# A change to a kernel

A Trainium2 kernel in raw Bass. Each change is traced through the code before it is run; then its result is given, and at the end why.

## The inputs

From the reference program:

~~~python
D_MODEL = 1024
BATCH = 1
SEQ = 512
DEPTH = 2
DEC_BATCH = 8
DEC_SEQ = 1
PAST_LEN = 2048
PAGE_SIZE = 128
N_A_LAYERS = DEPTH // 2
N_B_LAYERS = DEPTH - N_A_LAYERS
GROUP_CH = 16
N_GROUPS = D_MODEL // GROUP_CH
STATE_P = 64
DT_MIN = 0.001
DT_MAX = 0.1
N_HEADS = 16
HEAD_NOPE = 64
HEAD_ROPE = 32
HEAD_V = 64
KV_RANK = 256
Q_RANK = 384
ROPE_BASE = 10000.0
Q_BLOCK = 128
D_FF = 2816
FFN_RES = 0.5
EPS = 1e-6
NEG_BIG = -1e30
kernel_name = "yoco_s5_mla_macaron_step"
~~~

The reference program's inputs, by name, type and shape:

~~~text
x_prompt: float32 [1, 512, 1024]
x_sample: float32 [8, 1, 1024]
state_s5_re: float32 [1, 8, 64, 64]
state_s5_im: float32 [1, 8, 64, 64]
cache_ckv: float32 [160, 128, 256]
cache_kpe: float32 [160, 128, 32]
page_table: int32 [8, 16]
ffn_norm: float32 [2, 2, 1024]
ffn_w_gate: float32 [2, 2, 1024, 2816]
ffn_w_up: float32 [2, 2, 1024, 2816]
ffn_w_down: float32 [2, 2, 2816, 1024]
mix_norm: float32 [2, 1024]
s5_a_re: float32 [1, 64, 64]
s5_a_im: float32 [1, 64, 64]
s5_log_dt: float32 [1, 64]
s5_b_re: float32 [1, 64, 64, 16]
s5_b_im: float32 [1, 64, 64, 16]
s5_c_re: float32 [1, 64, 16, 64]
s5_c_im: float32 [1, 64, 16, 64]
s5_d: float32 [1, 1024]
s5_w_glu_v: float32 [1, 1024, 1024]
s5_w_glu_g: float32 [1, 1024, 1024]
mla_w_dq: float32 [1, 1024, 384]
mla_q_norm: float32 [1, 384]
mla_w_uq: float32 [1, 384, 16, 96]
mla_qn_norm: float32 [1, 64]
mla_qr_norm: float32 [1, 32]
mla_w_o: float32 [1, 1024, 1024]
kv_in_norm: float32 [1024]
kv_w_dkv: float32 [1024, 288]
kv_c_norm: float32 [256]
kv_kpe_norm: float32 [32]
kv_w_uk: float32 [256, 16, 64]
kv_w_uv: float32 [256, 16, 64]
~~~

## The kernel

This version passes the check below. Parts that the changes do not touch are left out, as marked.

~~~python
import math
from contextlib import ExitStack
import numpy as np
import concourse.bass as bass
from concourse import mybir
F32 = mybir.dt.float32
F32R = mybir.dt.float32r
I32 = mybir.dt.int32
BF16 = mybir.dt.bfloat16
ALU = mybir.AluOpType
ACT = mybir.ActivationFunctionType
AX = mybir.AxisListType
P = 128
# ... lines 14 to 16 left out
NB = 8
TOK = SEQ + NB
# ... lines 19 to 24 left out
NG = 64
GC = 16
NS = 64
L = 8
# ... lines 29 to 31 left out
QP = 4
NPAIR = NG // 2
NH = 16
DN = 64
DR = 32
DQ = DN + DR
DV = 64
R = 256
RT = R // P
QR = 384
QT = QR // P
PAST = 2048
PAGE = 128
# ... lines 45 to 50 stand in the diff
KB = PAST // NQ
NEG = -1e30
G_FFN = [[0, 8], [16, 24]]
G_MIX = [32, 40]
# ... lines 55 to 64 left out
C_GRP, C_ALL = C_COLS, C_COLS + D
S_STEPS = (3, 2, 1, 0)
T_STEPS = ((0, (0,)), (512, (1,)), (896, (2, 3)))
Q_POS = (0, 2, 1, 3)
# ... lines 69 to 74 stand in the diff
TWO_PI = (6.28125, 0.0019350051879882812, 3.01991598e-07)
PI_IN = 3.1415925
def constants():
    c = np.zeros((P, C_ALL), np.float32)
# ... lines 79 to 81 left out
    for m in range(P):
        lo = m % DR < DR // 2
        c[m + DR // 2 if lo else m - DR // 2, C_ROT + m] = -1.0 if lo else 1.0
    c[:, C_BD:C_BD + P] = (q[:, None] // 32) == (q[None, :] // 32)
    inv = (np.float32(10000.0) ** (-np.arange(DR // 2, dtype=np.float32) / np.float32(DR // 2))).astype(np.float32)
    pos = np.concatenate([np.arange(SEQ), np.full(NB, PAST)]).astype(np.float32)
    ang = (pos[None, :] * inv[q % (DR // 2)][:, None]).astype(np.float32)
# ... lines 89 to 95 left out
    for h in range(4):
        c[:, C_INR + 2 * NH - 4 + h] = (q // DR == h) / DR
# ... lines 98 to 102 left out
class Slots:
# ... lines 104 to 111 left out
    def arrived(self, n):
# ... lines 113 to 116 left out
        for _ in range(2 * NF):
            s.add(name, KD)
        for _ in range(2 * KD):
            s.add(name + "d", HF)
    ffn("ffn00")
    for _ in range(2 * KD):
# ... lines 123 to 128 left out
    for _ in range(QT):
        s.add("dq", KD)
    for _ in range(NH // 4):
        s.add("uq", 3 * QT)
    for _ in range(NH // 4):
        s.add("quad", 4 * RT, 2)
    for _ in range(KD):
# ... lines 136 to 138 left out
class Chain:
    def __init__(self, eng, sem):
        self.eng, self.sem, self.n = eng, sem, 0
    def __call__(self, ins):
        self.n = self.n + 1
        ins.then_inc(self.sem, 1)
        self.eng.wait_ge(self.sem, self.n)
def yoco_step(nc, inp, out):
# ... lines 147 to 150 left out
    with ctx:
        def take(scope, *tensors):
            return [scope.enter_context(nc.sbuf_tensor(*t)) for t in tensors]
        def sem(name):
            return ctx.enter_context(nc.semaphore(name))
# ... lines 156 to 165 left out
        raw = take(ctx, *[(f"raw{j}", [P, HF * P], F32) for j in range(2)])
        wh = take(ctx, *[(f"wh{j}", [P, HF * P], F32R) for j in range(2)])
        wl = take(ctx, *[(f"wl{j}", [P, HF * P], F32R) for j in range(2)])
        lpw, fcm, lst, pt = take(ctx, ("lpw", [NG, 2, L, NS], F32), ("fcm", [NG, 2, NS], F32),
                                 ("lst", [P, 2, 4, NPAIR], F32), ("pt", [1, NB * NPG], I32))
        with ExitStack() as s:
            xin, xsin, grow = take(s, ("xin", [P, 4, D], F32), ("xsin", [NB, D], F32),
                                        ("grow", [P, P], F32))
        with ExitStack() as s:
            hh, hl = take(s, ("hh", [P, NF, TOK], F32R), ("hl", [P, NF, TOK], F32R))
        with ExitStack() as s:
            u, xs, bz, cz, s0, sn, lpz, fz = take(
# ... lines 178 to 180 left out
            with ExitStack() as a:
                bnat, be, bp, wb, pr = take(
                    a, ("bnat", [P, 2, NPAIR, GC], F32), ("be", [P, 2, KD, P], F32), ("bp", [P, L, 2, NS], F32),
                    ("wb", [P, 2, L, 2, P], F32), ("pr", [P, 2, L * NS], F32))
            with ExitStack() as c:
                cp, ct, bt, kt, cpt = take(
                    c, ("cp", [P, 2, 2, L * NS], F32), ("ct", [P, 2, L + 1, 2, P], F32), ("bt", [P, 2, 2, P], F32),
                    ("kt", [P, L, P], F32), ("cpt", [P, 2, L * NS], F32))
        with ExitStack() as s:
            kpad, ckf, kpf, kw, cko, cks = take(s, ("kpad", [P, 35, TOK], F32), ("ckf", [P, RT, TOK], F32),
                                                ("kpf", [P, TOK], F32), ("kw", [P, RT + 1, TOK], F32),
                                                ("cko", [P, 4, R + DR], F32), ("cks", [NB, R + DR], F32))
        with ExitStack() as s:
# ... lines 194 to 201 stand in the diff
                        ("qsq", [P, 2, TOK], F32), ("uk", [P, RT, NH * DN], F32), ("ukT", [P, NH // 2, RT, P], F32))
                with ExitStack() as a:
                    qs, kk, vv, pp, pT, maskb, identb, mx, nm, sm, rs = take(
                        a, ("qs", [DQ, 4, SEQ], F32), ("kk", [DQ, 4, SEQ], F32), ("vv", [P, 2, 4, 2 * P], F32), ("pp", [P, 2, 10 * P], F32),
# ... lines 206 to 220 stand in the diff
        def prm(j, n=1):
            src, j = (cT[0:NG].rearrange("p r t -> p (r t)"), j) if j < 16 else (kpT[0:NG, :], j - 16)
            return src[:, j * NS:(j + n) * NS]
        mu = ta[:, :, :].rearrange("p a t -> p (a t)")[:, 0:NBK * 4 * NPAIR].rearrange("p (k w n) -> p k w n", k=NBK, w=4)
        s0r = sn[:, :, :, :].rearrange("p r n b -> p (r n b)").rearrange("p (j m) -> p j m", j=4)
        cpd = rbc[:, 0:L * NS]
        uv = cb[2][:, :, :].rearrange("p g r -> p (g r)")[:, 0:RT * NH * DV].rearrange("p (t m) -> p t m", t=RT)
        pb = ta[:, 0, 0:KB]
        pbT = ta[:, 1, 0:NQ * P].rearrange("p (m q) -> p m q", m=NQ)
        kbT = tb[:, 0, 0:4 * P].rearrange("p (g k) -> p g k", g=4)
        of = sq[:, 0, 0:NH // 2 * NB].rearrange("p (i b) -> p i b", b=NB)
# ... lines 232 to 258 left out
        a_k, a_ke, a_v, a_ve, a_mk, a_s, a_m, a_e, a_p, a_t, a_te, a_to, a_o, a_oh, a_ol, a_kp = (sem("att_" + n) for n in (
            "k", "k_sb", "v", "v_sb", "mask", "s", "max", "exp", "p", "tr", "tr_a", "tr_d", "o", "oh", "ol", "kpe"))
        a_qs = [sem("att_qs0"), sem("att_qs1")]
        d_in, d_kin = [sem(f"dec_in{j}") for j in range(3)], [sem(f"dec_kin{j}") for j in range(3)]
        d_uv, d_pt, d_t, d_ta, d_td, d_s, d_m, d_e, d_pt2, d_pe, d_o, d_oe, d_rt, d_w, d_we, d_ws, d_wp, d_l, d_fin, d_of, d_oh, d_ol = (
            sem("dec_" + n) for n in ("uv", "pt", "tr", "tr_a", "tr_d", "s", "max", "exp", "p_tr", "p_sb", "o", "o_sb", "rows",
# ... lines 265 to 292 left out
        def query_cols(par):
            def part(first, width, at_):
                def of_(buf, as_read=False):
                    rows = buf[par][:, 0:QT * 4 * DQ].rearrange("p (k m) -> p k m", k=QT)
                    if as_read:
                        return rows.rearrange("p k (h d) -> p k h d", d=DQ)[:, :, :, first:first + width]
                    return rows[:, :, at_:at_ + 4 * width].rearrange("p k (h d) -> p k h d", d=width)
                return of_
            def rotary(b):
                def of_(buf, as_read=False):
                    rows = buf[par][:, 0:QT * 4 * DQ].rearrange("p (k m) -> p k m", k=QT)
                    if as_read:
                        return rows.rearrange("p k (a b d) -> p k a b d", a=2, b=2)[:, :, :, b, DN:DQ]
# ... lines 306 to 325 stand in the diff
            if i % 2:
                at_ = (1152, 896, 512, 0)[t]
                return pp[:, h, at_:at_ + w]
            buf, at_ = ((sq, 256), (sq, 0), (tb, 0), (ta, 0))[t]
            return buf[:, h, at_:at_ + w]
        def chunk_scan(own, tt, tmp, lo, hi, done=None):
# ... lines 332 to 334 left out
            def advance(dst, src, k, w):
                both = [tmp[:, i, 0:2 * n * w].rearrange("p (r n b) -> p r n b", r=2, n=n) for i in range(2)]
                for i in range(2):
                    got = tt(both[i], mu[:, k, 2 * i:2 * i + 2, lo:hi].unsqueeze(3).to_broadcast([P, 2, n, w]),
                             src[:, i:i + 1, :, :].to_broadcast([P, 2, n, w]), ALU.mult)
# ... lines 340 to 354 left out
        def _(sp):
            sp.dma_start(xsin[:, :], inp["x_sample"][:, 0, :]).then_inc(x_in[4], 16)
            def load_x(j):
                sp.dma_start(xin[:, :, 256 * j:256 * j + 256],
                             inp["x_prompt"][0].rearrange("(t p) d -> p t d", p=P)[:, :, 256 * j:256 * j + 256]).then_inc(x_in[j], 16)
            def load(n, par, src, nk, width=P):
                if not (isinstance(n, int) and n < 2):
                    sp.wait_ge(w_lo, n - 1)
                sp.dma_start(raw[par][:, 0:nk * width].rearrange("p (k m) -> p k m", m=width), src).then_inc(w_in[par], 16)
# ... lines 364 to 392 left out
            sp.wait_ge(x_upd, UPD["ffn00"] + KD)
            for r, nm_ in enumerate(("re", "im")):
                sp.dma_start(bnat[:, r, :, :], inp[f"s5_b_{nm_}"][0].rearrange("(n h) p c -> (h p) n c", h=2)).then_inc(s_in, 16)
                sp.dma_start(cz[:, r, :, :], inp[f"s5_c_{nm_}"][0].rearrange("(t g) c p -> (g c) t p", g=8)).then_inc(s_in, 16)
# ... lines 397 to 403 left out
            dkv = inp["kv_w_dkv"].rearrange("(k p) f -> p k f", p=P)
            for j in range(RT):
                load(KV + j, (KV + j) % 2, dkv[:, :, j * P:j * P + P], KD)
            sp.wait_ge(w_lo, KV + 1)
            for j in range(4):
                sp.dma_start(raw[(KV + 2) % 2][:, 0:KD * P].rearrange("p (k r m) -> p k r m", k=KD, r=4)[:, :, j, :],
                             dkv[:, :, R:R + DR]).then_inc(w_in[(KV + 2) % 2], 16)
            ffn("ffn10")
            dq = inp["mla_w_dq"][0].rearrange("(k p) f -> p k f", p=P)
            for j in range(QT):
                load(DQ0 + j, (DQ0 + j) % 2, dq[:, :, j * P:j * P + P], KD)
            uq = inp["mla_w_uq"][0].rearrange("(k p) h d -> p k (h d)", p=P)
            for j in range(2):
                load(UQ0 + j, (UQ0 + j) % 2, uq[:, :, j * 4 * DQ:(j + 1) * 4 * DQ], QT, 4 * DQ)
            sp.wait_ge(w_used, DQ0)
            sp.dma_start(uk[:, :, :], inp["kv_w_uk"].rearrange("(t p) h d -> p t (h d)", p=P)).then_inc(l_in, 16)
            for j in range(2, NH // 4):
                load(UQ0 + j, (UQ0 + j) % 2, uq[:, :, j * 4 * DQ:(j + 1) * 4 * DQ], QT, 4 * DQ)
            ukd = inp["kv_w_uk"].rearrange("(t p) h d -> p t (h d)", p=P)
            uvd = inp["kv_w_uv"].rearrange("(t p) h d -> p t (h d)", p=P)
            def load_quad(q):
                n, par = PR0 + q, (PR0 + q) % 2
                sp.wait_ge(w_lo, n - 1)
                for o, src in ((0, ukd), (2 * RT, uvd)):
                    sp.dma_start(raw[par][:, o * P:(o + 2 * RT) * P].rearrange("p (t m) -> p t m", t=RT),
                                 src[:, :, 2 * q * P:2 * (q + 1) * P]).then_inc(w_in[par], 16)
            wo = inp["mla_w_o"][0].rearrange("(k p) f -> p k f", p=P)
            load_quad(0)
            load_quad(1)
            def query_rows(i):
                for h in range(2):
# ... lines 435 to 440 stand in the diff
            sp.wait_ge(q_n, NQT)
            sp.wait_ge(q_rdy, NH // 4)
            query_rows(0)
            query_rows(1)
            for i in range(2, NH // 2):
                if i % 2 == 0 and i // 2 + 1 < NH // 4:
                    load_quad(i // 2 + 1)
                elif i % 2 == 0:
                    load(WO0, WO0 % 2, wo[:, :, 0:P], KD)
# ... lines 450 to 457 stand in the diff
            sp.dma_start(uv[:, :, :], uvd).then_inc(d_uv, 16)
            with sp.Fori(1, KD // 2) as i:
                for j in range(2):
                    load(i * 2 + (WO0 + j), (WO0 + j) % 2, wo[:, :, bass.ds((i * 2 + j) * P, P)], KD)
            ffn("ffn11")
            sp.wait_ge(y_sb, KD // 2)
            sp.dma_start(out[0][0].rearrange("(t p) d -> p t d", p=P)[:, :, 0:512], yo[:, :, 0:512]).then_inc(y_out, 16)
            sp.dma_start(out[1][:, 0, 0:512], yso[:, 0:512]).then_inc(y_out, 16)
            sp.wait_ge(y_sb, KD)
            sp.dma_start(out[0][0].rearrange("(t p) d -> p t d", p=P)[:, :, 512:1024], yo[:, :, 512:1024]).then_inc(y_out, 16)
            sp.dma_start(out[1][:, 0, 512:1024], yso[:, 512:1024]).then_inc(y_out, 16)
            sp.wait_ge(y_out, 64)
            sp.wait_ge(k_out, 64)
            sp.wait_ge(s_fo, 96)
        @block.scalar
        def _(act):
            own = Chain(act, ach)
            run = nc.scalar.activation
            act.dma_start(cst[:, 0:P], inp["consts"][:, 0:P]).then_inc(id_in, 16)
            act.dma_start(cst[:, P:C_COS], inp["consts"][:, P:C_COS]).then_inc(c_in, 16)
            act.dma_start(cst[:, C_ST:C_COLS], inp["consts"][:, C_ST:C_COLS]).then_inc(c_in, 16)
            act.dma_start(cst[0:NG, C_COS:C_COS + D], inp["consts"][0:NG, C_GRP:C_ALL]).then_inc(c_in, 16)
            for r, nm_ in enumerate(("re", "im")):
                act.dma_start(prm(r), inp[f"s5_a_{nm_}"][0]).then_inc(p_in, 16)
            act.dma_start(prm(2)[:, 0:1], inp["s5_log_dt"][0].rearrange("(g a) -> g a", a=1)).then_inc(p_in, 16)
            act.dma_start(pt[:, :], inp["page_table"].rearrange("b (g a) -> a (b g)", a=1)).then_inc(d_pt, 16)
            def hi(n, par_, width=None):
# ... lines 485 to 487 left out
                act.wait_ge(w_in[par_], slots.arrived(n))
                if n >= 2:
                    act.wait_ge(w_used, n - 1)
                run(wh[par_][:, 0:size], raw[par_][:, 0:size], ACT.Copy).then_inc(w_hi, 1)
            def his(n, width=None):
                hi(n, n % 2, width)
            def his_q(n):
                act.wait_ge(w_in[n % 2], slots.arrived(n))
# ... lines 496 to 499 left out
            def hi_loop(n0, i, step, size):
                par_ = n0 % 2
                act.wait_ge(w_in[par_], i * (8 * step) + slots.arrived(n0))
                act.wait_ge(w_used, i * step + (n0 - 1))
                run(wh[par_][:, 0:size], raw[par_][:, 0:size], ACT.Copy).then_inc(w_hi, 1)
            def square(tick, par_, src, upd):
# ... lines 506 to 508 left out
                run(sq[0:src.shape[0], par_, 0:TOK], src, ACT.Square).then_inc(sq_rdy, 1)
# ... lines 510 to 512 left out
            def high(name, k):
                g = GAIN[name]
                run(xh[:, k, :], x[:, k, :], ACT.Copy, scale=gain[:, g + k:g + k + 1]).then_inc(xh_rdy, 1)
# ... lines 516 to 529 left out
            def ffn(name):
# ... lines 531 to 541 left out
                def hidden(f, j, hi2, hi3, prev=None):
# ... lines 543 to 549 left out
                    run(hh[:, bass.ds(f, 1), :].rearrange("p a t -> p (a t)"), ta[:, j, :], ACT.Copy).then_inc(f_hi, 1)
# ... lines 551 to 571 left out
                def updated(d, tick, par_, upd):
# ... lines 573 to 575 left out
                    src = x[:, d, :] if isinstance(d, int) else x[:, bass.ds(d, 1), :].rearrange("p a t -> p (a t)")
# ... lines 577 to 590 left out
            def kv_std():
                act.wait_ge(ss_done, SQ["kp"] + 1)
                run(sd[:, 0:QTR], ps[:, 4, 0:QTR], ACT.Sqrt, bias=epsc[:, 0:1], scale=1.0 / R)
                run(sd[:, QTR:2 * QTR], ps[:, 5, 0:QTR], ACT.Sqrt, bias=epsc[:, 0:1], scale=1.0 / DR).then_inc(std_rdy, 1)
            def kv_out():
# ... lines 596 to 598 left out
                run(cks[:, :], ps[0:NB, 5, 0:R + DR], ACT.Copy).then_inc(k_oe, 1)
# ... lines 600 to 602 left out
            run(s0[:, :, :, :], ps[:, 0, :].rearrange("p (r b n) -> p r n b", r=2, b=NB), ACT.Copy).then_inc(s_ev, 1)
            def chunk_inputs(t):
# ... lines 605 to 607 left out
                run(xsm[:, :, QP * t:QP * t + QP, :], x_ps[:, :, QP * NCH:QP * (NCH + NB)].rearrange("p r (q c) -> p r q c", q=QP), ACT.Copy).then_inc(s_xe, 1)
            for t in range(KD):
# ... lines 610 to 613 left out
                run(fz[:, t % 2, :], ps[:, 6, 0:2 * NS], ACT.Copy).then_inc(s_z, 1)
# ... lines 615 to 625 left out
            run(sq[0:2 * NPAIR, 1, 0:P], ps[0:2 * NPAIR, 7, 0:P], ACT.Copy).then_inc(s_fe, 1)
# ... lines 627 to 631 left out
            def powers(t):
# ... lines 633 to 636 left out
                run(lpz[:, t % 2, :, :], ps[:, 3:5, :], ACT.Copy).then_inc(s_z, 1)
            def out_matrices(t):
# ... lines 639 to 641 left out
                src = ps[0:NS, 3:8, :].rearrange("p b (k q h c) -> p (b k) q h c", k=4, q=QP, h=2)
# ... lines 643 to 654 left out
            for t in range(KD):
# ... lines 656 to 664 left out
                run(xh[:, t, :], sq[:, t % 2, 0:TOK], ACT.Copy).then_inc(xh_rdy, 1)
            act.dma_start(cst[:, C_COS:C_ST], inp["consts"][:, C_COS:C_ST]).then_inc(t_in, 16)
# ... lines 667 to 701 left out
            for k in range(QT):
                act.wait_ge(xn_rdy, XN["dq"] + k + 1)
                run(cqh[:, k, :], ta[:, k % 2, :], ACT.Copy).then_inc(xh_rdy, 1)
            for k in range(RT):
                run(chh[:, k, :], cT[:, k, :], ACT.Copy).then_inc(k_ch, 1)
# ... lines 707 to 721 left out
            act.wait_ge(q_ss, NQT)
            run(sd[:, 0:QTR], ps[:, 4, 0:QTR], ACT.Sqrt, bias=epsc[:, 0:1]).then_inc(q_sd, 1)
            for i in range(NH // 2):
                act.wait_ge(l_tr, i + 1)
                run(ukT[:, i, :, :], ps[:, i % 2, 0:RT * P].rearrange("p (t m) -> p t m", t=RT), ACT.Copy).then_inc(l_ev, 1)
# ... lines 727 to 733 left out
            run(snew[:, :, :], ps[0:NB, 3, 0:NB * HP].rearrange("p (b h) -> p b h", b=NB), ACT.Copy).then_inc(l_rdy, 1)
            run(identb[:, :], ident, ACT.Copy)
            run(maskb[:, :], cst[:, C_MASK:C_MASK + P], ACT.Copy).then_inc(a_mk, 1)
            def keys(i):
                act.wait_ge(a_k, i + 1)
                for h in range(2):
                    last = run(kk[0:DN, 2 * (i % 2) + h, :], ps[DN * h:DN * h + DN, 7, :], ACT.Copy)
                last.then_inc(a_ke, 1)
            def softmax(i, n):
                t = S_STEPS[n]
                act.wait_ge(a_m, i * NSS + n + 1)
# ... lines 745 to 750 left out
            def probs(i, f):
                h, s = divmod(f, 3)
# ... lines 753 to 757 left out
                run(pT[:, h, c:c + w], ps[:, 4 + f % 2, 0:w], ACT.Copy).then_inc(a_te, 1)
            def weighted(i):
                act.wait_ge(a_o, i + 1)
                run(xh[:, i, 0:SEQ], ps[:, 6, :], ACT.Copy).then_inc(a_oh, 1)
            his(PR0 + 1)
            keys(0)
# ... lines 764 to 769 stand in the diff
                    his(PR0 + i // 2 + 2)
                if more:
                    softmax(i + 1, 0)
                if i >= 1:
                    weighted(i - 1)
                probs(i, 0)
                if more:
                    softmax(i + 1, 1)
                if i + 2 < NH // 2:
                    keys(i + 2)
                probs(i, 2)
# ... lines 781 to 799 stand in the diff
                act.wait_ge(d_m, b + 1)
                if b >= 1:
                    act.wait_ge(d_pt2, b)
                run(pb, ps[:, 2 + b % 2, :], ACT.Exp, bias=nmb[:, b:b + 1], scale=SCALE, accum_out=lb[:, b:b + 1]).then_inc(d_e, 1)
                if b + 1 < NB:
                    for q in range(2, 9, 2):
                        turned(b + 1, q)
                act.wait_ge(d_o, b + 1)
                run(ob[:, b, :], ps[:, 5 + b % 2, 0:R], ACT.Copy).then_inc(d_oe, 1)
            act.wait_ge(d_w, 1)
            run(mrow[:, :, :], mrow[:, :, :], ACT.Exp, scale=SCALE)
            run(nrow[:, :], nrow[:, :], ACT.Exp, scale=SCALE).then_inc(d_we, 1)
            act.wait_ge(d_of, 1)
            run(xh[:, :, SEQ:TOK], of[:, :, :], ACT.Copy).then_inc(d_oh, 1)
# ... lines 814 to 823 left out
        def _(dve):
            own = Chain(dve, dch)
            V = nc.vector
            tt, stt, ts, copy = V.tensor_tensor, V.scalar_tensor_tensor, V.tensor_scalar, V.tensor_copy
# ... lines 828 to 857 left out
            for k in range(KD):
                dve.wait_ge(x_tr, k + 2)
                copy(x[:, k, 0:SEQ], ps[:, (2, 3, 6, 7)[k % 4], :]).then_inc(x_upd, 1)
                if k == 1:
                    dve.wait_ge(g_tr, 1)
                    copy(gain[:, 0:32], ps[:, 0, 0:32]).then_inc(g_rdy, 1)
# ... lines 864 to 893 left out
            def ffn(name):
# ... lines 895 to 900 left out
                def hidden(f, j, lo2, lo3, mid=None, late=None):
# ... lines 902 to 917 left out
                    tt(hl[:, bass.ds(f, 1), :].rearrange("p a t -> p (a t)"), ta[:, j, :],
                       hh[:, bass.ds(f, 1), :].rearrange("p a t -> p (a t)"), ALU.subtract).then_inc(f_lo, 1)
# ... lines 920 to 939 left out
                def result(d, j):
# ... lines 941 to 944 left out
                    copy(yso[:, bass.ds(d * P, P)], ps[0:NB, 5 + 2 * j, 0:P]).then_inc(y_sb, 1)
# ... lines 946 to 963 left out
            def kv_norm():
                dve.wait_ge(rb_rdy, NORM["ckv"])
# ... lines 966 to 984 left out
            for w in range(2):
                for h in range(2):
                    for c, r, sign in ((0, 0, 1.0), (1, 1, 1.0), (2, 1, -1.0), (3, 0, 1.0)):
                        first = (2 * w + r) * NG + h
# ... lines 989 to 1002 left out
            for t in range(KD):
# ... lines 1004 to 1009 left out
                q0, q1 = (pr[:, r, 0:2 * NS].rearrange("p (r s) -> p r s", r=2) for r in range(2))
# ... lines 1011 to 1124 left out
            for k in range(RT):
                dve.wait_ge(k_ch, k + 1)
                tt(chl[:, k, :], cT[:, k, :], chh[:, k, :], ALU.subtract).then_inc(k_cl, 1)
# ... lines 1128 to 1134 left out
            def rope(n):
# ... lines 1136 to 1142 left out
                tt(qq[:, tile, :], ta[:, 0, :], tb[:, 0, :], ALU.add).then_inc(q_rdy, 1)
            for n, tile in enumerate(Q_ORDER):
                dve.wait_ge(q_rb, n + 1)
                gq = G_QR if n < NH // 4 else G_QN
                stt(halves(qq[:, tile, :]), halves(qq[:, tile, :]), gain[:, gq:gq + 1], banks(4 + 2 * (n % 2)), ALU.mult, ALU.mult).then_inc(q_n, 1)
# ... lines 1148 to 1155 left out
            def values(q, part):
# ... lines 1157 to 1162 left out
                copy(vv[:, q % 2, 2 * part:2 * part + 2, :], ps[:, 7, :].rearrange("p (t m) -> p t m", t=2)).then_inc(a_ve, 1)
            def maximum(i, n):
                t = S_STEPS[n]
                step = i * NSS + n
                dve.wait_ge(a_s, step + 1)
# ... lines 1168 to 1171 left out
            def normalise(i, n):
                t = S_STEPS[n]
                dve.wait_ge(a_e, i * NSS + n + 1)
# ... lines 1175 to 1179 left out
            def probs(i, f):
                h, s = divmod(f, 3)
# ... lines 1182 to 1186 left out
                copy(pT[:, h, c:c + w], ps[:, 4 + f % 2, 0:w]).then_inc(a_to, 1)
# ... lines 1188 to 1191 left out
            values(0, 0)
            values(0, 1)
            maximum(0, 0)
            for n in range(1, NSS):
# ... lines 1196 to 1201 stand in the diff
                    maximum(i + 1, 0)
                if i >= 1:
                    weighted(i - 1)
                probs(i, 1)
                if i % 2 == 0 and more:
                    los(PR0 + i // 2 + 2)
                if more:
                    maximum(i + 1, 1)
                    normalise(i + 1, 0)
                    maximum(i + 1, 2)
                probs(i, 3)
                if more:
# ... lines 1214 to 1232 stand in the diff
                ts(nmb[:, b:b + 1], mb[:, b:b + 1], -SCALE, None, ALU.mult).then_inc(d_m, 1)
                if b + 1 < NB:
                    turned(b + 1, 1)
                    turned(b + 1, 3)
# ... lines 1237 to 1239 left out
                copy(pbT[:, :, :], ps[:, 4, :].rearrange("p (m q) -> p m q", m=NQ)).then_inc(d_pe, 1)
                if b + 1 < NB:
                    turned(b + 1, 5)
                    turned(b + 1, 7)
            dve.wait_ge(l_rdy, 1)
            eye = ident[0:NB, 0:NB].unsqueeze(2).to_broadcast([NB, NB, HP])
            own(tt(own_w[:, :, :], snew[:, :, :], eye, ALU.mult))
            own(V.tensor_reduce(own_s[:, :], own_w[:, :, :].rearrange("p b h -> p h b"), AX.X, ALU.add))
            dve.wait_ge(d_rt, 1)
            copy(mrow[:, :, :], ps[0:NB, 0, 0:P].rearrange("p (q h) -> p q h", q=NQ))
            own(copy(lrow[:, :, :], ps[0:NB, 1, 0:P].rearrange("p (q h) -> p q h", q=NQ)))
            own(V.tensor_reduce(grow1[:, :], mrow[:, :, :].rearrange("p q h -> p h q"), AX.X, ALU.max))
            own(tt(grow1[:, :], grow1[:, :], own_s[:, :], ALU.max))
            tt(nrow[:, :], own_s[:, :], grow1[:, :], ALU.subtract)
            tt(mrow[:, :, :], mrow[:, :, :], grow1[:, :].unsqueeze(1).to_broadcast([NB, NQ, HP]), ALU.subtract).then_inc(d_w, 1)
            dve.wait_ge(d_we, 1)
            own(tt(lrow[:, :, :], lrow[:, :, :], mrow[:, :, :], ALU.mult))
            own(V.tensor_reduce(trow[:, :], lrow[:, :, :].rearrange("p q h -> p h q"), AX.X, ALU.add))
            own(tt(trow[:, :], trow[:, :], nrow[:, :], ALU.add))
            own(V.reciprocal(grow1[:, :], trow[:, :]))
            own(tt(nrow[:, :], nrow[:, :], grow1[:, :], ALU.mult))
            tt(mrow[:, :, :], mrow[:, :, :], grow1[:, :].unsqueeze(1).to_broadcast([NB, NQ, HP]), ALU.mult)
            tt(own_w[:, :, :], nrow[:, :].unsqueeze(1).to_broadcast([NB, NB, HP]), eye, ALU.mult).then_inc(d_ws, 1)
            dve.wait_ge(d_wp, 1)
            copy(nwt[:, :, :], ps[:, 3, 0:NB * HP].rearrange("p (b h) -> p b h", b=NB))
# ... lines 1265 to 1295 left out
        def _(pe):
# ... lines 1297 to 1315 left out
            def turn(dst, src, rows=P):
                return nc.tensor.transpose(dst, src, ident[0:rows, 0:rows])
# ... lines 1318 to 1336 left out
            for k in range(KD):
# ... lines 1338 to 1343 left out
                if k == 1:
                    pe.wait_ge(gf_in, 16)
                    turn(ps[:, 0, 0:32], grow[0:32, :], 32).then_inc(g_tr, 1)
            pe.wait_ge(filled, 2)
            def ffn(name):
# ... lines 1349 to 1368 left out
                else:
# ... lines 1370 to 1379 left out
                    if name == "ffn00":
                        pe.wait_ge(c_in, 48)
                        pe.wait_ge(g_in, 240)
                        turn(ps[:, 5, 0:G_ROWS], grow[0:G_ROWS, :], G_ROWS).then_inc(g_tr, 1)
# ... lines 1384 to 1402 left out
                def result(d):
# ... lines 1404 to 1408 left out
                    turn(ps[0:NB, 5 + 2 * (d % 2), 0:P], x[:, d, SEQ:TOK]).then_inc(y_tr, 1)
# ... lines 1410 to 1426 left out
            def kv_spread():
                pe.wait_ge(rstd_rdy, NORM["ckv"])
# ... lines 1429 to 1435 left out
            def kv_turn():
# ... lines 1437 to 1444 left out
                turn(ps[0:NB, 5, R:R + DR], kpT[0:DR, SEQ:TOK], DR).then_inc(k_op, 1)
# ... lines 1446 to 1496 left out
            turn(ps[0:2 * NPAIR, 7, 0:P], xs[:, :, :, NCH].rearrange("p r n -> p (r n)")).then_inc(s_fp, 1)
# ... lines 1498 to 1503 left out
            def turn_out(t):
# ... lines 1505 to 1511 left out
                for k in range(2 * L + 4):
                    j, r = divmod(k, 2)
                    if j == 0:
                        src = cz[:, r, t, :]
                    elif j <= L:
                        src = cp[:, t % 2, r, (j - 1) * NS:j * NS]
                    else:
                        src = bz[:, t, r, :]
# ... lines 1520 to 1643 left out
            pe.wait_ge(q_n, NQT)
# ... lines 1645 to 1659 left out
            def keys(i):
# ... lines 1661 to 1666 left out
                if i >= 2:
                    pe.wait_ge(a_ve, i)
# ... lines 1669 to 1673 left out
            def values(q, part):
                par_ = (PR0 + q) % 2
                pe.wait_ge(a_ke, 2 * q + 1 + (part if q else 1))
                if q == 0 and part == 1:
                    pe.wait_ge(a_ve, 1)
# ... lines 1679 to 1689 left out
            def scores(i, n):
                t = S_STEPS[n]
                step, b = i * NSS + n, 2 * (n % 2)
                if n == 0:
                    pe.wait_ge(a_ke, i + 1)
                    pe.wait_ge(a_qs[i % 2], 64 * (i // 2 + 1))
# ... lines 1696 to 1707 left out
                got.then_inc(a_s, 1)
            def turned_probs(i, f):
                h, s = divmod(f, 3)
                if f == 0:
                    pe.wait_ge(a_p, (i + 1) * NSS)
# ... lines 1713 to 1716 left out
                for kb_ in T_STEPS[s][1]:
                    for q in range(kb_, 4):
                        got = turn(ps[:, 4 + f % 2, c:c + P], prob(i, h, q)[:, kb_ * P:kb_ * P + P])
                        c = c + P
                got.then_inc(a_t, 1)
            def weighted(i):
                pe.wait_ge(a_te, 3 * (i + 1))
                pe.wait_ge(a_to, 3 * (i + 1))
                pe.wait_ge(a_ve, 2 * (i // 2) + 2)
# ... lines 1726 to 1734 left out
                got.then_inc(a_o, 1)
            keys(0)
            keys(1)
            values(0, 0)
# ... lines 1739 to 1744 stand in the diff
                    scores(i + 1, 0)
                if i >= 1:
                    weighted(i - 1)
                turned_probs(i, 0)
                if more:
# ... lines 1750 to 1752 left out
                    keys(i + 2)
                if more:
                    scores(i + 1, 2)
                turned_probs(i, 2)
# ... lines 1757 to 1783 stand in the diff
                pe.wait_ge(d_ta, 5 * (b + 1))
                pe.wait_ge(d_td, 4 * (b + 1))
                if b >= 2:
                    pe.wait_ge(d_e, b - 1)
                for r in range(RT):
                    for c in range(NQ):
                        mm(ps[HP * c:HP * c + HP, 2 + j, :], qlat[:, r, b, :], cbT[:, r, KB * c:KB * c + KB],
                           start=r == 0, stop=False, skip_group_check=True)
                for s_ in range(4):
                    for c in range(NQ):
                        got = mm(ps[HP * c:HP * c + HP, 2 + j, s_ * P:s_ * P + P], qpe[:, b, s_, :], kbT[:, c, :],
                                 start=False, stop=True, skip_group_check=True)
                got.then_inc(d_s, 1)
                if b + 1 < NB:
                    for q in range(4):
                        turned(b + 1, q)
# ... lines 1800 to 1802 left out
                for m in range(NQ):
                    got = turn(ps[:, 4, m * P:m * P + P], pb[:, m * P:m * P + P])
                got.then_inc(d_pt2, 1)
                if b + 1 < NB:
                    for q in range(4, 9):
                        turned(b + 1, q)
# ... lines 1809 to 1811 left out
                elif b == 1:
# ... lines 1813 to 1820 left out
            turn(ps[0:NB, 1, 0:P], lb[:, :]).then_inc(d_rt, 1)
            pe.wait_ge(d_ws, 1)
            mm(ps[:, 3, 0:NB * HP], ones[0:NB, :], own_w[:, :, :].rearrange("p b h -> p (b h)"), start=True, stop=True)
            turn(ps[:, 4, 0:NB], mrow[:, :, :].rearrange("p q h -> p (q h)"), NB).then_inc(d_wp, 1)
# ... lines 1825 to 1848 left out
        def _(pool):
# ... lines 1850 to 1861 left out
            for r0, n, src in rows:
                pool.dma_start(grow[r0:r0 + n, :], src).then_inc(g_in if r0 else gf_in, 16)
            for j in range(2):
                pool.dma_start(grow[G_QN:G_QN + 1, j * DN:j * DN + DN], inp["mla_qn_norm"]).then_inc(g_in, 16)
            for j in range(4):
                pool.dma_start(grow[G_QR:G_QR + 1, j * DR:j * DR + DR], inp["mla_qr_norm"]).then_inc(g_in, 16)
                pool.dma_start(grow[G_KPE:G_KPE + 1, j * DR:j * DR + DR],
                              inp["kv_kpe_norm"].rearrange("(a p) -> a p", a=1)).then_inc(g_in, 16)
# ... lines 1870 to 1948 left out
            pool.dma_start(out[6][0].rearrange("(t p) r -> p t r", p=P), cko[:, :, 0:R]).then_inc(k_out, 16)
            pool.dma_start(out[7][0].rearrange("(t p) r -> p t r", p=P), cko[:, :, R:R + DR]).then_inc(k_out, 16)
            pool.dma_start(out[8][:, 0, :], cks[:, 0:R]).then_inc(k_out, 16)
            pool.dma_start(out[9][:, 0, :], cks[:, R:R + DR]).then_inc(k_out, 16)
# ... lines 1953 to 1960 stand in the diff
       "ffn_norm", "ffn_w_gate", "ffn_w_up", "ffn_w_down", "mix_norm",
       "s5_a_re", "s5_a_im", "s5_log_dt", "s5_b_re", "s5_b_im", "s5_c_re", "s5_c_im", "s5_d", "s5_w_glu_v", "s5_w_glu_g",
       "mla_w_dq", "mla_q_norm", "mla_w_uq", "mla_qn_norm", "mla_qr_norm", "mla_w_o",
       "kv_in_norm", "kv_w_dkv", "kv_c_norm", "kv_kpe_norm", "kv_w_uk", "kv_w_uv"]
OUTS = [(1, SEQ, D), (NB, 1, D), (1, 1, NG, NS), (1, 1, NG, NS), (1, NB, NG, NS), (1, NB, NG, NS),
        (1, SEQ, R), (1, SEQ, DR), (NB, 1, R), (NB, 1, DR)]
def kernel(**inputs):
# ... lines 1968 to 1972 left out
    inp = {name: nc.dram_tensor(name, a.shape, mybir.dt.from_np(a.dtype), kind="ExternalInput").ap()
           for name, a in arrays.items()}
    out = [nc.dram_tensor(f"out_{i}", shape, F32, kind="ExternalOutput").ap() for i, shape in enumerate(OUTS)]
    yoco_step(nc, inp, out)
    r = run_bass_kernel_spmd(nc, [arrays], core_ids=[0])
    return tuple(r.results[0][f"out_{i}"] for i in range(len(OUTS)))
~~~

## The check

Each version is built for the chip and then run in the instruction-level simulator with its race detector on. The run must end, and the outputs must be finite and agree with the reference within bounds. A version can fail by a data race, a semaphore race, a deadlock, NaN or inf, wrong values, a read of memory that it has not written, or a refusal by the build. The simulator fills memory that was never written with NaN and refuses most reads of bytes that still belong to an earlier tile.

## Change 1, to the kernel above

~~~diff
--- before.py
+++ after.py
@@ -45,6 +45,8 @@
 NPG = PAST // PAGE
 NPOOL = 160
 SP_PG = 9
+N_SP, N_POOL = 2 * SP_PG - 1, 2 * (NPG - SP_PG) + 1
+AHEAD = 5
 SCALE = float(DQ) ** -0.5
 HP = 32
 NQ = P // HP
@@ -69,6 +71,7 @@
 NQT = 3 * NH // 4
 Q_ORDER = [NH // 2 + g for g in range(NH // 4)] + list(range(NH // 2))
 NSS = len(S_STEPS)
+AFTER_CH = 2 * NPG * (R + DR) - (NQT + 2 * RT) * TOK
 XQ = 48
 INV2PI = 1.0 / (2.0 * math.pi)
 MAGIC = 12582912.0
@@ -194,8 +197,8 @@
             qlat, qpe, snew = take(s, ("qlat", [P, RT, NB, HP], F32), ("qpe", [P, NB, 4, HP], F32),
                                    ("snew", [NB, NB, HP], F32))
             with ExitStack() as m:
-                qq, chh, chl = take(m, ("qq", [P, NQT, TOK], F32), ("chh", [P, RT, TOK], F32R),
-                                    ("chl", [P, RT, TOK], F32R))
+                qq, chh, chl, _ = take(m, ("qq", [P, NQT, TOK], F32), ("chh", [P, RT, TOK], F32R),
+                                       ("chl", [P, RT, TOK], F32R), ("after_ch", [P, AFTER_CH], F32))
                 with ExitStack() as a:
                     cqf, cqh, cql, qsq, uk, ukT = take(
                         a, ("cqf", [P, QT, TOK], F32), ("cqh", [P, QT, TOK], F32R), ("cql", [P, QT, TOK], F32R),
@@ -206,15 +209,14 @@
                         ("pT", [P, 2, 10 * P], F32), ("maskb", [P, P], BF16), ("identb", [P, P], BF16),
                         ("mx", [P, 2, 4, 2], F32), ("nm", [P, 2, 4, 2], F32), ("sm", [P, 2, 4, 2], F32), ("rs", [P, 2, 4, 2], F32))
             with ExitStack() as m:
-                cb, kb = [], []
-                for j in range(3):
-                    cb += take(m, (f"cb{j}", [P, NPG, R], F32))
-                    kb += take(m, (f"kb{j}", [P, NPG, DR], F32))
-                cbT, mb, nmb, lb, ob, mrow, lrow, grow1, nrow, trow, own_s, own_w = take(
-                    m, ("cbT", [P, RT, PAST], F32), ("mb", [P, NB], F32), ("nmb", [P, NB], F32),
+                cb = take(m, *[(f"cb{j}", [P, NPG, R], F32) for j in range(2)])
+                kb = take(m, *[(f"kb{j}", [P, NPG, DR], F32) for j in range(2)])
+                cbT, cb2, kb2, mb, nmb, lb, ob, mrow, lrow, grow1, nrow, trow, own_s, own_w = take(
+                    m, ("cbT", [P, RT, PAST], F32), ("cb2", [P, NPG, R], F32), ("kb2", [P, NPG, DR], F32), ("mb", [P, NB], F32), ("nmb", [P, NB], F32),
                     ("lb", [P, NB], F32), ("ob", [P, NB, R], F32),
                     ("mrow", [NB, NQ, HP], F32), ("lrow", [NB, NQ, HP], F32), ("grow1", [NB, HP], F32),
                     ("nrow", [NB, HP], F32), ("trow", [NB, HP], F32), ("own_s", [NB, HP], F32), ("own_w", [NB, NB, HP], F32))
+                cb, kb = cb + [cb2], kb + [kb2]
         ps = ctx.enter_context(nc.psum_tensor("ps", [P, 8, 512], F32))
         xsm = tb[:, 0, 0:2 * NPAIR * NB].rearrange("p (r n b) -> p r n b", r=2, n=NPAIR)
         nwt, wsel = (tb[:, i, 0:NB * HP].rearrange("p (b h) -> p b h", b=NB) for i in range(2))
@@ -306,20 +308,33 @@
                     return rows[:, :, 4 * DN + 2 * b * DR:4 * DN + 2 * (b + 1) * DR].rearrange("p k (a d) -> p k a d", a=2)
                 return of_
             return part(0, DN, 0), rotary(0), rotary(1)
-        def page_loader(eng, arrived, first, past):
+        def page_loader(eng, arrived, ckv, kpe):
+            every = sorted(set(ckv) | set(kpe))
+            numbers = {}
+            def number(b):
+                if b < NB:
+                    numbers[b] = {g: eng.value_load(pt[0:1, b * NPG + g:b * NPG + g + 1], min_val=0, max_val=NPOOL - 1)
+                                  for g in every}
+            eng.wait_ge(d_pt, 16)
+            for b in range(AHEAD):
+                number(b)
             def pages(b):
                 j = b % 3
-                found = [eng.value_load(pt[0:1, b * NPG + g:b * NPG + g + 1], min_val=0, max_val=NPOOL - 1)
-                         for g in range(first, past)]
                 if b == 0:
-                    eng.wait_ge(a_s, NH // 2 * NSS)
-                elif b < 3:
+                    eng.wait_ge(a_qs[0], 64 * (NH // 4))
+                    eng.wait_ge(a_qs[1], 64 * (NH // 4))
+                elif b == 1:
+                    eng.wait_ge(a_ve, NH // 2)
+                elif b == 2:
                     eng.wait_ge(a_ol, NH // 2)
                 else:
                     eng.wait_ge(d_o, b - 2)
-                for g, page in zip(range(first, past), found):
-                    eng.dma_start(cb[j][:, g, :], inp["cache_ckv"][bass.ds(page, 1)].rearrange("a p r -> p (a r)")).then_inc(arrived[j], 16)
-                    eng.dma_start(kb[j][:, g, :], inp["cache_kpe"][bass.ds(page, 1)].rearrange("a p r -> p (a r)")).then_inc(arrived[j], 16)
+                for g in every:
+                    if g in ckv:
+                        eng.dma_start(cb[j][:, g, :], inp["cache_ckv"][bass.ds(numbers[b][g], 1)].rearrange("a p r -> p (a r)")).then_inc(arrived[j], 16)
+                    if g in kpe:
+                        eng.dma_start(kb[j][:, g, :], inp["cache_kpe"][bass.ds(numbers[b][g], 1)].rearrange("a p r -> p (a r)")).then_inc(arrived[j], 16)
+                number(b + AHEAD)
             return pages
         def prob(i, h, t):
             w = P * (t + 1)
@@ -435,6 +450,7 @@
                     sp.dma_start(qs[0:DN, 2 * (i % 2) + h, :], qq[DN * h:DN * h + DN, i, 0:SEQ]).then_inc(a_qs[i % 2], 16)
                     r0 = DN * h + DR * (i % 2)
                     sp.dma_start(qs[DN:DQ, 2 * (i % 2) + h, :], qq[r0:r0 + DR, NH // 2 + i // 2, 0:SEQ]).then_inc(a_qs[i % 2], 16)
+            pages = page_loader(sp, d_in, range(SP_PG), range(SP_PG - 1))
             sp.wait_ge(q_ss, NQT)
             for j in range(4):
                 sp.dma_start(kk[DN:DQ, j, :], kpT[DN:DQ, 0:SEQ]).then_inc(a_kp, 16)
@@ -450,8 +466,6 @@
                 sp.wait_ge(a_s, (i - 1) * NSS)
                 query_rows(i)
             load(WO0 + 1, (WO0 + 1) % 2, wo[:, :, P:2 * P], KD)
-            sp.wait_ge(d_pt, 16)
-            pages = page_loader(sp, d_in, 0, SP_PG)
             for b in range(NB):
                 pages(b)
             sp.wait_ge(d_o, NB - 2)
@@ -764,6 +778,15 @@
             keys(1)
             for n in range(NSS):
                 softmax(0, n)
+            def turned(b, q):
+                act.wait_ge(d_t, b * 9 + q + 1)
+                if b >= 1:
+                    act.wait_ge(d_s, b)
+                src = ps[:, (0, 1, 7)[(b * 9 + q) % 3], :]
+                if q < 8:
+                    run(cbT[:, q // 4, (q % 4) * 512:(q % 4) * 512 + 512], src, ACT.Copy).then_inc(d_ta, 1)
+                else:
+                    run(kbT[:, :, :], src.rearrange("p (g k) -> p g k", g=4), ACT.Copy).then_inc(d_ta, 1)
             for i in range(NH // 2):
                 more = i + 1 < NH // 2
                 if i % 2 == 0 and more:
@@ -781,19 +804,14 @@
                 if more:
                     softmax(i + 1, 2)
                     softmax(i + 1, 3)
+                else:
+                    turned(0, 0)
                 probs(i, 4)
+            turned(0, 2)
+            turned(0, 4)
             weighted(NH // 2 - 1)
-            def turned(b, q):
-                act.wait_ge(d_t, b * 9 + q + 1)
-                if b >= 1:
-                    act.wait_ge(d_s, b)
-                src = ps[:, (0, 1, 7)[(b * 9 + q) % 3], :]
-                if q < 8:
-                    run(cbT[:, q // 4, (q % 4) * 512:(q % 4) * 512 + 512], src, ACT.Copy).then_inc(d_ta, 1)
-                else:
-                    run(kbT[:, :, :], src.rearrange("p (g k) -> p g k", g=4), ACT.Copy).then_inc(d_ta, 1)
-            for q in range(0, 9, 2):
-                turned(0, q)
+            turned(0, 6)
+            turned(0, 8)
             for b in range(NB):
                 if b + 1 < NB:
                     turned(b + 1, 0)
@@ -1196,6 +1214,11 @@
                 maximum(0, n)
                 normalise(0, n - 1)
             normalise(0, NSS - 1)
+            def turned(b, q):
+                dve.wait_ge(d_t, b * 9 + q + 1)
+                if b >= 1:
+                    dve.wait_ge(d_s, b)
+                copy(cbT[:, q // 4, (q % 4) * 512:(q % 4) * 512 + 512], ps[:, (0, 1, 7)[(b * 9 + q) % 3], :]).then_inc(d_td, 1)
             for i in range(NH // 2):
                 more = i + 1 < NH // 2
                 if more:
@@ -1214,19 +1237,17 @@
                     normalise(i + 1, 1)
                     maximum(i + 1, 3)
                     normalise(i + 1, 2)
+                else:
+                    turned(0, 1)
                 probs(i, 5)
                 if i + 2 < NH // 2:
                     values(i // 2 + 1, i % 2)
                 if more:
                     normalise(i + 1, 3)
+            turned(0, 3)
+            turned(0, 5)
             weighted(NH // 2 - 1)
-            def turned(b, q):
-                dve.wait_ge(d_t, b * 9 + q + 1)
-                if b >= 1:
-                    dve.wait_ge(d_s, b)
-                copy(cbT[:, q // 4, (q % 4) * 512:(q % 4) * 512 + 512], ps[:, (0, 1, 7)[(b * 9 + q) % 3], :]).then_inc(d_td, 1)
-            for q in range(1, 9, 2):
-                turned(0, q)
+            turned(0, 7)
             for b in range(NB):
                 dve.wait_ge(d_s, b + 1)
                 own(V.tensor_reduce(mb[:, b:b + 1], ps[:, 2 + b % 2, :], AX.X, ALU.max))
@@ -1739,6 +1760,21 @@
             values(0, 1)
             for n in range(NSS):
                 scores(0, n)
+            def turned(b, q):
+                j, n = b % 3, b * 9 + q
+                if q == 0:
+                    pe.wait_ge(d_in[j], (b // 3 + 1) * 16 * N_SP)
+                    pe.wait_ge(d_kin[j], (b // 3 + 1) * 16 * N_POOL)
+                if n >= 3:
+                    b0, q0 = divmod(n - 3, 9)
+                    pe.wait_ge(d_td if q0 % 2 else d_ta, (4 if q0 % 2 else 5) * b0 + q0 // 2 + 1)
+                for s in range(4):
+                    if q < 8:
+                        src = cb[j][:, 4 * (q % 4) + s, (q // 4) * P:(q // 4) * P + P]
+                    else:
+                        src = kb[j][:, 4 * s:4 * s + 4, :].rearrange("p g e -> p (g e)")
+                    got = turn(ps[:, (0, 1, 7)[n % 3], s * P:s * P + P], src)
+                got.then_inc(d_t, 1)
             for i in range(NH // 2):
                 more = i + 1 < NH // 2
                 if more:
@@ -1757,27 +1793,18 @@
                 if more:
                     scores(i + 1, 3)
                 turned_probs(i, 3)
+                if not more:
+                    turned(0, 0)
                 turned_probs(i, 4)
+                if not more:
+                    turned(0, 1)
                 turned_probs(i, 5)
                 if i + 2 < NH // 2:
                     values(i // 2 + 1, i % 2)
+            for q in range(2, 6):
+                turned(0, q)
             weighted(NH // 2 - 1)
-            def turned(b, q):
-                j, n = b % 3, b * 9 + q
-                if q == 0:
-                    pe.wait_ge(d_in[j], (b // 3 + 1) * 2 * 16 * SP_PG)
-                    pe.wait_ge(d_kin[j], (b // 3 + 1) * 2 * 16 * (NPG - SP_PG))
-                if n >= 3:
-                    b0, q0 = divmod(n - 3, 9)
-                    pe.wait_ge(d_td if q0 % 2 else d_ta, (4 if q0 % 2 else 5) * b0 + q0 // 2 + 1)
-                for s in range(4):
-                    if q < 8:
-                        src = cb[j][:, 4 * (q % 4) + s, (q // 4) * P:(q // 4) * P + P]
-                    else:
-                        src = kb[j][:, 4 * s:4 * s + 4, :].rearrange("p g e -> p (g e)")
-                    got = turn(ps[:, (0, 1, 7)[n % 3], s * P:s * P + P], src)
-                got.then_inc(d_t, 1)
-            for q in range(9):
+            for q in range(6, 9):
                 turned(0, q)
             for b in range(NB):
                 j = b % 2
@@ -1953,8 +1980,7 @@
             pool.wait_ge(x_upd, UPD["ffn10"] + KD)
             G.memset(qlat[:, :, :, :], 0.0)
             G.memset(qpe[:, :, :, :], 0.0).then_inc(m_zero, 1)
-            pool.wait_ge(d_pt, 16)
-            pages = page_loader(pool, d_kin, SP_PG, NPG)
+            pages = page_loader(pool, d_kin, range(SP_PG, NPG), range(SP_PG - 1, NPG))
             for b in range(NB):
                 pages(b)
 INS = ["x_prompt", "x_sample", "state_s5_re", "state_s5_im", "cache_ckv", "cache_kpe", "page_table",
~~~

### Trace

1. Hunks in order.
- Adds `N_SP` = 17, `N_POOL` = 15, `AHEAD` = 5.
- Adds `AFTER_CH` = 2·16·288 − (12+4)·520 = 896.
- Pads the first `m` scope with `after_ch` after `chl`.
- Reorders the decode scope: `cb0, cb1, kb0, kb1, cbT, cb2, kb2`, then the small tensors.
- `page_loader`: waits on `d_pt`, loads page numbers five batches ahead, new waits on `a_qs`, `a_ve`, `a_ol`.
- SP builds the loader before `wait_ge(q_ss, NQT)`; ckv pages 0–8, kpe pages 0–7.
- ACT, DVE and PE run `turned(0, q)` during and just after pair 7: banks 0, 1, 7, `cbT`, `d_t`, `d_ta`, `d_td`.
- PE waits use `N_SP`, `N_POOL`.
- Pool loads ckv pages 9–15, kpe pages 8–15.

2. Layout, in floats from the start of the `m` scopes. The size of the padding fits sibling scopes that share addresses; the allocator is not printed.
First scope: `qq` 0–6240, `chh` 6240–7280, `chl` 7280–8320, `after_ch` 8320–9216. Attention scope from 9216: `qs` 9216–11264, `kk` 11264–13312, `vv` 13312–15360, `pp` 15360–17920, `pT` 17920–20480.
Decode scope: `cb0` 0–4096, `cb1` 4096–8192, `kb0` 8192–8704, `kb1` 8704–9216, `cbT` 9216–13312, `cb2` 13312–17408, `kb2` 17408–17920, `mb`… from 17920.
So `cb0` lies on `qq`; `cb1` on `qq`, `chh`, `chl`; `kb0` on the last 128 floats of `chl` and the pad; `cbT` on `qs` and `kk`; `cb2`, `kb2` on `vv`, `pp`. Growth is 3584 bytes in one scope; the full total cannot be formed.

3. DMA counts. SP issues 9 + 8 = 17 DMAs a batch, Pool 7 + 8 = 15. PE waits `16 * N_SP` = 272 and `16 * N_POOL` = 240 per round of slot j. For b = 3 the waits are 544 and 480, issued after `d_o >= 1`. Each wait is the full count of its slot, and every page g in 0–15 is covered once for `cb` and once for `kb`. Closed.

4. Batch 0 into `cb0`: are the readers of `qq` finished? `query_rows(i)` posts four DMAs, 64 in all, to `a_qs[i % 2]`. Eight pairs give 256 on each; the wait is `64 * (NH // 4)` = 256. The last `query_rows(7)` follows `a_s >= 24`. The earlier PE uses of `qq` precede `scores` in PE program order. Closed for `cb0`.

5. Batch 0 into `kb0`: this overlaps `chl` floats 8192–8320, that is `chl[:, 1, 392:520]`. Page 0 of `kb0` is 8192–8224 and pages 1–3 run to 8320; SP writes these. The diff's own guard for `chh`/`chl` is `a_ve >= NH // 2`, but it is placed only under `b == 1`. What does batch 0 know? `a_qs[1] >= 256` implies `a_s >= 24`, the end of `scores(5, 3)`. With `scores(i + 1, n)` issued in trip i, that is trip i = 4.
PE work after that point: `values(i // 2 + 1, i % 2)` gives `values(3, 0)` at the end of trip 4 and `values(3, 1)` at the end of trip 5; `keys(i + 2)` gives `keys(7)` in trip 5. These build keys and values for the prompt from the quad weights and the latent, whose hi and lo halves are `chh` and `chl` (`tt(chl[:, k, :], cT, chh, ALU.subtract)`). Their matmul lines are left out, but `chh`/`chl` live in the outer `m` scope through attention, and the new `b == 1` wait treats `values` as their last reader. Prompt tokens 392–511 of `chl[:, 1, :]` fall inside the overlap; `values(3, 1)` covers token tiles 2 and 3, tokens 256–511.

6. Does anything else on SP delay `pages(0)`? Between `query_rows(7)` and `pages(0)` stands `load(WO0 + 1, ...)`, which waits `w_lo >= WO0`. With slots PR0..PR0+3 for the quads and WO0 = PR0+4, the wait `n - 1` frees the raw slot of index WO0−1 = PR0+3, the last quad. On DVE, `los(PR0 + i // 2 + 2)` in trip i = 2 is `los(PR0 + 3)`; trip 4 is `los(WO0)`. Either count is reached by trip 4, before `keys(7)` and `values(3, 1)` in trip 5. This wait therefore gives no order against them. The old line `wait_ge(a_s, NH // 2 * NSS)` (32) went with the removed block, and it covered `keys(7)` and all `values`, since `scores(7, 3)` in trip 6 follows them. Finding: SP's DMA writes to `kb[0][:, 0:4, :]` are unordered against PE reads of `chl` in trip 5. No semaphore chain links them on any schedule.

7. Batch 1: `a_ve >= 8` follows DVE's copy of `values(3, 1)`, which PE issues after `keys(7)`; the Trainium skill, PSUM page, states matmuls complete in program order. `cb1` over `chh`/`chl` is safe. Its `qq` part is covered by the earlier `a_qs` wait on the same engine. Closed.

8. Batch 2: `a_ol >= 8` follows the last `weighted`, so `vv` and `pp` are free. Closed.

9. Early `turned(0, q)`. PE writes bank 0 (n = 0) and bank 1 (n = 1) in trip 7. Scores use banks `2 * (n % 2)` onward; the last readers are `maximum(7, n)` and `softmax(7, n)`. `turned_probs(7, 0)` waits `a_p >= 32`, and `normalise` waits `a_e`, so both readers are done. Bank 7 (n = 2): PE's `weighted(6)` waits `a_ve >= 8`, and `scores(7, 0)` waits `a_ke >= 8`. Closed. `cbT` over `qs`/`kk`: ACT and DVE write after `d_t`, which follows `scores(7, 3)` on PE. Closed.

10. Deadlock check in trip 7. PE: tp3, t0, tp4, t1, tp5, t2..t5, weighted(7). ACT: probs 2, t0, probs 4, t2, t4, weighted. DVE: probs 3, t1, probs 5, t3, t5, weighted. PE's t3 waits `d_ta >= 1`, t4 `d_td >= 1`, t5 `d_ta >= 2`; each comes from an earlier step. `pages(0)` needs only events of trip 4. No cycle.

11. Registers. SP holds up to 5 × 9 = 45 page values, Pool 5 × 8 = 40, against 9 and 7 before. The Trainium skill does not say how many registers an engine has, so a refusal at build remains possible but cannot be shown. `d_pt` is posted early by ACT, so the moved wait does not block.

12. Weighing. The build risk of step 11 is unproven. The fault of steps 5 and 6 follows from printed sizes and waits: `kb0` starts 128 floats before `chl` ends, and batch 0 is released at `a_s >= 24`, before `keys(7)` and `values(3, 1)`. The simulator could report it as a read of bytes under another tensor, but it is first an unordered DMA write against a PE read. The forecast is a data race.

Verdict before the run: it fails with a data race (chance of passing: 17 in 100).

### Result

The version failed with a data race.

~~~text
RaceCondition: Single-core race (core 0)
READ(chl) without proper synchronization with prior op WRITE(kb0) that updates dec_in0 to 32, but this READ only waited on dec_in0 >= 0. The prior op is SDMA packets on HWDGE queue of SP (qSPDynamicHW) engines 0,1,2,3,4,5,6,7,8,9,10,11,12,13,14,15 (#270 on engine 0).
Prior Instruction I-748 :  SP DMACopy out=[dt.float32@kb0_set:[[512, 128], [1, 32]], R64[SP_bcreg0_lo:SP_bcreg0_hi]] in=[dt.float32@cache_kpe_set:R[SP_tmp_746][[32, 128], [1, 32]], R64[SP_bcreg0_lo:SP_bcreg0_hi]] queue=qSPDynamicHW mode=Copy oob_is_err=True cce_op=AluOpType.bypass single_packet=False ant_dge_precooked=True  update:S[dec_in0]+=16
Current Instruction I-12425 :  PE Matmult out=[dt.float32@ps_set+3584:[[4096, 128], [1, 512]]] in=[dt.float32r@chl_set+520:[[1040, 128], [1, 512]], dt.float32r@wh1_set+384:[[1408, 128], [1, 128]]] start_tensor_calc=False stop_tensor_calc=False tile_size=(128, 128) tile_position=(0, 0) 
~~~

## Trying a fix

Steps 5 and 6 found this fault. I-748 is SP's kpe page 0 write into `kb0`, raising `dec_in0` to 32; I-12425 reads `chl` from offset 520, row 1, into bank 7, with `wh1` at 384, which fits `keys(7)`. A repair must move `kb0` off `chl` and keep the early release.

~~~diff
--- before.py
+++ after.py
@@ -210,6 +210,7 @@
                         ("mx", [P, 2, 4, 2], F32), ("nm", [P, 2, 4, 2], F32), ("sm", [P, 2, 4, 2], F32), ("rs", [P, 2, 4, 2], F32))
             with ExitStack() as m:
-                cb = take(m, *[(f"cb{j}", [P, NPG, R], F32) for j in range(2)])
-                kb = take(m, *[(f"kb{j}", [P, NPG, DR], F32) for j in range(2)])
+                cb0, kb0, cb1, kb1 = take(m, ("cb0", [P, NPG, R], F32), ("kb0", [P, NPG, DR], F32),
+                                          ("cb1", [P, NPG, R], F32), ("kb1", [P, NPG, DR], F32))
+                cb, kb = [cb0, cb1], [kb0, kb1]
                 cbT, cb2, kb2, mb, nmb, lb, ob, mrow, lrow, grow1, nrow, trow, own_s, own_w = take(
                     m, ("cbT", [P, RT, PAST], F32), ("cb2", [P, NPG, R], F32), ("kb2", [P, NPG, DR], F32), ("mb", [P, NB], F32), ("nmb", [P, NB], F32),
~~~

`kb0` moves to floats 4096 to 4608, inside `qq`, whose prompt reads the `a_qs` waits cover. `cb1` takes 4608 to 8704 and `kb1` 8704 to 9216, so only batch 1, behind `a_ve >= 8`, touches `chh` and `chl`. The total stays 9216 floats and `cbT` does not move. The new risk is a left-out late reader of `qq` tiles 7 or 8, or another early race that this one hid; both look unlikely. Chance of passing: 86 in 100.

The patched version passed the check.

The run confirms that the reorder removes the `kb0` race and shows no second fault; the patched version was not run on a chip. This is a cure: no wait is added and no overlap is given up. That a repair "must" move `kb0` is too strict: holding the DMAs into `kb0` of batch 0 until `a_ve >= NH // 2` should also order them after the reads of `chl`, but gives up part of the early release; that was not run. "Only batch 1" in the forecast is too narrow: batches 4 and 7 reuse `cb1`, later and behind `d_o`. The match to `keys(7)` rests on left-out matmul lines. That no left-out reader of `qq` remains is borne out by this run alone.

## Why change 1 failed

Engines synchronize only through semaphores, as the Trainium skill states in "Trainium Architecture — The Big Picture". That two sibling scopes share addresses orders nothing; the overlap itself comes from the code.

Before the change `kb0` stood at float 4096, on `qq`, and batch 0 waited `a_s >= NH // 2 * NSS`. Either one kept this write off a live `chl`.

A chip can be harmed too: a DMA that lands first replaces the low halves of latent values of tokens 392–511 with cache data before the matmul reads them (not run).

The trace in hindsight. Steps 2, 5 and 6 decided it, and they hold.

Step 2 assumed that sibling scopes share addresses; the message bears this out. Step 5 inferred from left-out matmul lines that `keys` and `values` read `chl`; the message shows such a read, likely that of `keys(7)`. Whether `values(3, 1)` races as well was not run. Step 6 assumed WO0 = PR0+4, which is not printed. Step 1 counts `a_ol` among the new waits, but batch 2 already waited for `a_ol >= NH // 2`; only those on `a_qs` and `a_ve` are new there.

The register doubt of step 11 is settled: the build accepted the kernel, and the patched version keeps `AHEAD = 5`.

To carry over. When a change reorders tensors in a scope that shares addresses with a sibling scope, or moves a write into such a tensor earlier, add up the offsets of every destination. Then check that each write is ordered after the last read and the last write of each tensor underneath.
